# A change to a kernel

A Trainium2 kernel in Tile. Each change is traced through the code before it is run; then its result is given, and at the end why.

## The inputs

From the reference program:

~~~python
D_MODEL = 2048
BATCH = 1
SEQ = 256
DEPTH = 1
N_MEM = 256
HG_HEADS = 16
HG_KDIM = 128
HG_VDIM = 128
D_HG = HG_HEADS * HG_KDIM
D_HG_V = HG_HEADS * HG_VDIM
M2_HEADS = 32
M2_HEADDIM = 64
D_M2 = M2_HEADS * M2_HEADDIM
M2_GROUPS = 8
M2_DSTATE = 128
M2_CONV = 4
D_XBC = D_M2 + 2 * M2_GROUPS * M2_DSTATE
CHUNK = 64
XA_HEADS = 4
XA_HEADDIM = D_MODEL // XA_HEADS
D_FF = 5632
FFN_CONV = 3
NORM_EPS = 1e-6
M2_NORM_EPS = 1e-5
LB_FLOOR = 1e-30
IN_SPLITS = (D_HG, D_HG, D_HG_V, D_HG_V, D_M2, D_XBC, M2_HEADS, D_MODEL, D_MODEL)
N_IN = D_HG + D_HG + D_HG_V + D_HG_V + D_M2 + D_XBC + M2_HEADS + D_MODEL + D_MODEL
kernel_name = "hybrid_hgrn2_mamba2_gated_xattn_convglu"
_drawn_inputs = setup_inputs
def setup_inputs(seed: int = 0) -> dict:
    key = jax.random.key(seed)
    ks = jax.random.split(key, 32)
    L = DEPTH
    f32 = jnp.float32
    def nrm(k, shape, scale):
        return jax.random.normal(k, shape, f32) * scale
    dt0 = jnp.exp(jax.random.uniform(ks[8], (L, M2_HEADS), f32) * (math.log(0.1) - math.log(0.001))
                  + math.log(0.001))
    return {
        "x": nrm(ks[0], (BATCH, SEQ, D_MODEL), 1.0),
        "mem": nrm(ks[1], (BATCH, N_MEM, D_MODEL), 1.0),
        "mix_norm_g": 1.0 + nrm(ks[2], (L, D_MODEL), 0.02),
        "w_in": nrm(ks[3], (L, D_MODEL, N_IN), D_MODEL ** -0.5),
        "hg_lb_logits": 1.0 + nrm(ks[4], (L, D_HG), 0.3),
        "hg_norm_g": 1.0 + nrm(ks[5], (L, D_HG_V), 0.02),
        "m2_conv_w": nrm(ks[6], (L, M2_CONV, D_XBC), M2_CONV ** -0.5),
        "m2_conv_b": nrm(ks[7], (L, D_XBC), 0.02),
        "m2_dt_bias": dt0 + jnp.log(-jnp.expm1(-dt0)),
        "m2_A_log": jnp.log(jax.random.uniform(ks[9], (L, M2_HEADS), f32, 1.0, 16.0)),
        "m2_D": 1.0 + nrm(ks[10], (L, M2_HEADS), 0.1),
        "m2_norm_g": 1.0 + nrm(ks[11], (L, D_M2), 0.02),
        "w_branch_hg": nrm(ks[12], (L, D_HG_V, D_MODEL), D_HG_V ** -0.5),
        "w_branch_m2": nrm(ks[13], (L, D_M2, D_MODEL), D_M2 ** -0.5),
        "w_out": nrm(ks[14], (L, D_MODEL, D_MODEL), D_MODEL ** -0.5),
        "mem_norm_g": 1.0 + nrm(ks[15], (D_MODEL,), 0.02),
        "xa_norm_g": 1.0 + nrm(ks[16], (L, D_MODEL), 0.02),
        "xa_wq": nrm(ks[17], (L, D_MODEL, D_MODEL), D_MODEL ** -0.5),
        "xa_wkv": nrm(ks[18], (L, D_MODEL, 2 * D_MODEL), D_MODEL ** -0.5),
        "xa_wo": nrm(ks[19], (L, D_MODEL, D_MODEL), D_MODEL ** -0.5),
        "ffn_norm_g": 1.0 + nrm(ks[20], (L, D_MODEL), 0.02),
        "ffn_w_up": nrm(ks[21], (L, D_MODEL, 2 * D_FF), D_MODEL ** -0.5),
        "ffn_conv_w": nrm(ks[22], (L, FFN_CONV, D_FF), FFN_CONV ** -0.5),
        "ffn_conv_b": nrm(ks[23], (L, D_FF), 0.02),
        "ffn_w_down": nrm(ks[24], (L, D_FF, D_MODEL), D_FF ** -0.5),
        "final_norm_g": 1.0 + nrm(ks[25], (D_MODEL,), 0.02),
    }
def setup_inputs(seed=0):
    import zlib
    import numpy as np
    out = dict(_drawn_inputs(seed))
    spreads = {}
    factors = {'hg_norm_g': 5.746,
     'm2_conv_b': 4.096,
     'm2_norm_g': 6.069,
     'mem_norm_g': 8.0,
     'xa_norm_g': 8.0,
     'ffn_norm_g': 4.325,
     'ffn_conv_b': 6.233,
     'final_norm_g': 2.725}
    for name, (base, spread) in spreads.items():
        noise = np.random.default_rng([zlib.crc32(name.encode()), seed]).standard_normal(out[name].shape)
        drawn = base * np.exp(spread * noise) if base else spread * noise
        out[name] = __import__('jax').numpy.asarray(drawn.astype(out[name].dtype))
    for name, factor in factors.items():
        out[name] = (out[name] * factor).astype(out[name].dtype)
    return out
~~~

## The kernel

This version passes the check below. Parts that the changes do not touch are left out, as marked.

~~~python
from contextlib import ExitStack
import numpy as np
import concourse.bass as bass
import concourse.tile as tile
from concourse import mybir
from concourse._compat import with_exitstack
F32 = mybir.dt.float32
F32R = mybir.dt.float32r
I32 = mybir.dt.int32
U8 = mybir.dt.uint8
AF = mybir.ActivationFunctionType
ALU = mybir.AluOpType
AX = mybir.AxisListType
PSUM = bass.MemoryType.PSUM
DRAM = bass.MemoryType.DRAM
P = 128
T = 256
D = 2048
KD = D // P
FF = 5632
KF = FF // P
HEADS = 16
GROUPS = 8
EPS = 1e-6
M2_EPS = 1e-5
LN2 = 0.6931471805599453
LEVELS = (1, 2, 4, 8, 16, 32, 64)
PCOLS = {}
_off = 0
for _n, _w in (("mem_g", KD), ("mix_g", KD), ("xa_g", KD), ("ffn_g", KD),
               ("hg_g", KD), ("m2_g", KD), ("lb", KD), ("m2_cw", 128), ("m2_cb", 32),
               ("m2_d", KD), ("f_cw", KF * 3), ("f_cb", KF), ("dtb", 1), ("alog", 1)):
    PCOLS[_n] = (_off, _w)
    _off += _w
NPAR = _off
SMALL = 5
B = 32
NS = 6
NST = 7
def down_steps(half):
    rest = list(range(NST, KF // 2))
    if half:
        rest = rest[-4:] + rest[:-4]
    steps = []
    for s in range(NST):
        steps += [(False, rest.pop(0)) for _ in range(2 if s < NST - 1 else 1)] + [(True, s)]
    return steps + [(False, k) for k in rest]
MASKW = SMALL * B
CONSTW = P + T + P + B
@with_exitstack
def hybrid_trunk(ctx, tc, xT, memT, par, cst, msk, w_k0, w_ka, w_va, w_hg, w_hv, w_ghg, w_bhg, w_dt,
                 w_m2, w_gm2, w_bm2, w_out, w_q, w_o, w_up, w_dn, fin_g, outT):
    nc = tc.nc
    V, S, G, PE = nc.vector, nc.scalar, nc.gpsimd, nc.tensor
    cp = ctx.enter_context(tc.tile_pool(name="cp", bufs=1))
    dp = ctx.enter_context(tc.tile_pool(name="dp", bufs=1, space=DRAM))
    big = ctx.enter_context(tc.tile_pool(name="big", bufs=1))
    wp = ctx.enter_context(tc.tile_pool(name="wp", bufs=3))
    pj = ctx.enter_context(tc.tile_pool(name="pj", bufs=4, space=PSUM))
    pl = ctx.enter_context(tc.tile_pool(name="pl", bufs=2, space=PSUM))
    pm_ = ctx.enter_context(tc.tile_pool(name="pmisc", bufs=2, space=PSUM))
    pin = []
    def mm(*args, **kwargs):
        ins = PE.matmul(*args, **kwargs)
        if pin:
            tc.keep_in_program_order(ins)
# ... lines 67 to 76 left out
    NF = 2
# ... lines 78 to 88 left out
    sums = {len(order) - KF + KF // 2 * i + j for i in range(2)
            for j, (seven, _) in enumerate(down_steps(i)) if seven}
    AHEAD = 2
    WB = 5
    ready = []
    state = {"issued": 0, "used": 0}
    def halves(w, c, d):
        raw, cols, parts = w
        half = (cols // 256) * 128
        a, b = (0, half) if c < half else (half, cols)
        if c == a:
            hi = wp.tile([P, 1024], F32R, name="hi", bufs=WB)
            lo = wp.tile([P, 1024], F32R, name="lo", bufs=WB)
            parts.append((a, b, hi, lo))
        _, _, hi, lo = parts[-1]
        S.copy(out=hi[:, c - a:d - a], in_=raw[:, c:d])
        V.tensor_tensor(out=lo[:, c - a:d - a], in0=raw[:, c:d],
                        in1=hi[:, c - a:d - a].bitcast(F32), op=ALU.subtract)
    def fetch(pool=wp, name="raw", bufs=3):
        src = order[state["issued"]]
        state["issued"] += 1
        w = (pool.tile([P, 2048], F32, name=name, bufs=bufs), src.shape[1], [])
        return src, w
    def issue():
        seven = state["issued"] in sums
        src, w = fetch()
        cols = w[1]
        nc.sync.dma_start(out=w[0][:, 0:cols], in_=src)
        if seven:
            ready.append(seven_forms(w[0]))
            return
        half = (cols // 256) * 128
        halves(w, 0, half)
        halves(w, half, cols)
        ready.append(w[2])
    def seven_forms(raw):
        b11, b22, b12, b21 = [raw[:, 512 * i:512 * (i + 1)] for i in range(4)]
        forms = []
        def both(c, d):
            hi = wp.tile([P, 1024], F32R, name="hi", bufs=WB)
            lo = wp.tile([P, 1024], F32R, name="lo", bufs=WB)
            S.copy(out=hi[:, 0:d - c], in_=raw[:, c:d])
            V.tensor_tensor(out=lo[:, 0:d - c], in0=raw[:, c:d], in1=hi[:, 0:d - c].bitcast(F32),
                            op=ALU.subtract)
            forms.extend((hi[:, i:i + 512], lo[:, i:i + 512]) for i in range(0, d - c, 512))
        both(0, 1024)
        G.dma_start(out=b11, in_=b12, accum_op=ALU.add)
        G.dma_start(out=b12, in_=b22, accum_op=ALU.add)
        G.dma_start(out=b22, in_=b11, accum_op=ALU.add)
        both(0, 1024)
        both(1024, 2048)
        G.dma_start(out=b21, in_=b22, accum_op=ALU.add)
        both(1536, 2048)
        return forms
    background = []
    def step():
        pin.append(True)
        for gen in list(background):
            if next(gen, False) is False:
                background.remove(gen)
        pin.pop()
    def drain():
        while background:
            step()
    def pause(n):
        for _ in range(n):
            yield True
    def prefetch(ahead):
        while state["issued"] < min(state["used"] + ahead, len(order)):
            issue()
    def weights():
        step()
        prefetch(1 + AHEAD)
        state["used"] += 1
        parts = ready.pop(0)
        return parts if state["used"] - 1 in sums else viewer(parts)
    def viewer(parts):
        def view(j, width):
            for a, b, hi, lo in parts:
                if a <= j * width < b:
                    o = j * width - a
                    return hi[:, o:o + width], lo[:, o:o + width]
        return view
    def hl_run(ps, parts, first, last):
        n = len(parts) - 1
        for i, (wh, _, hl) in enumerate(parts):
            mm(ps, lhsT=wh, rhs=hl, start=first and i == 0, stop=False)
        for i, (_, wl, hl) in enumerate(parts):
            mm(ps[:, 0:T], lhsT=wl, rhs=hl[:, 0:T], start=False, stop=last and i == n)
    def mm_run(ps, w, items, first, last):
        hl_run(ps, [(*w(j, P), hl) for j, hl in items], first, last)
    def project(hl):
        w = weights()
        ps = pj.tile([P, 512], F32, name="proj")
        mm_run(ps, w, [(k, hl[:, k, :]) for k in range(KD)], True, True)
        return ps
    def project_tok(hl):
        ps = [pj.tile([P, 512], F32, name="proj") for _ in range(2)]
        for i in range(4):
            w = weights()
            for j in range(4):
                k = 4 * i + j
                wh, wl = w(j, 512)
                for g in range(2):
                    x1 = hl[:, k, g * P:(g + 1) * P]
                    x2 = hl[:, k, T + g * P:T + (g + 1) * P]
                    mm(ps[g], lhsT=x1, rhs=wh, start=(k == 0), stop=False)
                    mm(ps[g], lhsT=x1, rhs=wl, start=False, stop=False)
                    mm(ps[g], lhsT=x2, rhs=wh, start=False, stop=(k == KD - 1))
        return ps
    def join(pool, ps, out):
        tmp = pool.tile([P, T], F32, name="jt", bufs=2)
        S.copy(out=tmp, in_=ps[:, T:2 * T])
        V.tensor_tensor(out=out, in0=ps[:, 0:T], in1=tmp, op=ALU.add)
    def join_add(pool, ps, res, out):
        tmp = pool.tile([P, T], F32, name="jt", bufs=2)
        V.tensor_tensor(out=out, in0=ps[:, 0:T], in1=res, op=ALU.add)
        S.copy(out=tmp, in_=ps[:, T:2 * T])
        V.tensor_tensor(out=out, in0=out, in1=tmp, op=ALU.add)
    def split_scaled(dst, src, g):
        S.activation(out=dst[:, 0:T], in_=src, func=AF.Copy, scale=g)
        V.scalar_tensor_tensor(out=dst[:, T:2 * T], in0=src, scalar=g, in1=dst[:, 0:T].bitcast(F32),
                               op0=ALU.mult, op1=ALU.subtract)
    def split(dst, src):
        S.copy(out=dst[..., 0:T], in_=src)
        V.tensor_tensor(out=dst[..., T:2 * T], in0=src, in1=dst[..., 0:T].bitcast(F32), op=ALU.subtract)
    def rsqrt(out, ps, scale, eps_t):
        S.activation(out=out, in_=ps, func=AF.Ln, bias=eps_t, scale=scale)
        S.activation(out=out, in_=out, func=AF.Exp, scale=-0.5)
    def sumsq(pool, acc, src, first):
        if first:
            S.activation(out=acc, in_=src, func=AF.Square)
        else:
            sq = pool.tile([P, T], F32, name="sq", bufs=2)
            S.activation(out=sq, in_=src, func=AF.Square)
            V.tensor_tensor(out=acc, in0=acc, in1=sq, op=ALU.add)
    def row_rsqrt(pool, out, acc):
        ps = pm_.tile([P, 512], F32, name="misc")
        mm(ps[:, 0:T], lhsT=ones, rhs=acc, start=True, stop=True)
        rsqrt(out, ps[:, 0:T], 1.0 / D, eps_t)
    def col_rsqrt(out, acc):
        ps = pm_.tile([P, 512], F32, name="misc")
        for g in range(2):
            mm(ps[:, g:g + 1], lhsT=acc[:, g * P:(g + 1) * P], rhs=ones[:, 0:1],
                      start=True, stop=True)
        rsqrt(out, ps[:, 0:2], 1.0 / D, eps_t)
    s1 = big.tile([P, KD, 512], F32R, name="s1")
    s2 = big.tile([P, KD, 512], F32R, name="s2")
    par_t = cp.tile([P, NPAR], F32, name="par_t")
    cst_t = cp.tile([P, CONSTW], F32, name="cst_t")
    msk_t = cp.tile([P, MASKW], U8, name="msk_t")
    ones = cp.tile([P, P], F32, name="ones")
    eps_t = cp.tile([P, 1], F32, name="eps_t")
    eps2_t = cp.tile([P, 1], F32, name="eps2_t")
# ... lines 243 to 245 left out
    def pc(name, i=0, n=1):
        o, _ = PCOLS[name]
        return par_t[:, o + i:o + i + n]
    eye = cst_t[:, 0:P]
    smask = cst_t[:, P:P + T]
    tri = cst_t[:, P + T:P + T + P]
    eyeb = cst_t[:, P + T + P:CONSTW]
    kT_d = dp.tile([P, KD, T], F32, name="kT_d")
    h2_d = dp.tile([P, KD, T], F32, name="h2_d")
    cum_d = dp.tile([32, T], F32, name="cum_d")
    r_mc = cp.tile([P, 2], F32, name="r_mc")
    with tc.tile_pool(name="st", bufs=1) as st:
        mraw = st.tile([P, KD, T], F32, name="mraw")
        xraw = big.tile([P, KD, T], F32, name="h")
        mski = st.tile([P, MASKW], I32, name="mski")
        macc = st.tile([P, T], F32, name="macc")
        xacc = st.tile([P, T], F32, name="xacc")
        r_mb = st.tile([P, T], F32, name="r_mb")
        r_xb = st.tile([P, T], F32, name="r_xb")
        nc.scalar.dma_start(out=par_t[:, 0:7 * KD], in_=par[:, 0:7 * KD])
        nc.scalar.preload_act_table_set("natural_log_exp_and_others")
        wps = pm_.tile([P, 512], F32, name="misc")
        for _ in range(8):
            mm(wps[:, 0:P], lhsT=ones, rhs=ones, start=True, stop=True)
        pss = [pj.tile([P, 512], F32, name="proj") for _ in range(4)] \
            + [pl.tile([P, 512], F32, name="lev") for _ in range(NS - 4)]
        W = NS * P
        def first_block(k, raw):
            split_scaled(s1[:, k, :], mraw[:, k, :], pc("mem_g", k))
            hi = wp.tile([P, 1024], F32R, name="hi", bufs=WB)
            lo = wp.tile([P, 1024], F32R, name="lo", bufs=WB)
            for c, d in ((0, W // 2), (W // 2, W)) if k < 2 else ((0, W),):
                S.copy(out=hi[:, c:d], in_=raw[:, c:d])
                V.tensor_tensor(out=lo[:, c:d], in0=raw[:, c:d], in1=hi[:, c:d].bitcast(F32),
                                op=ALU.subtract)
            sumsq(st, macc, mraw[:, k, :], k == 0)
            return hi, lo
        def column(n, k):
            c = slice(n * P, (n + 1) * P)
            return parts[k][0][:, c], parts[k][1][:, c], s1[:, k, :]
        parts = {}
        for kk in range(KD // 2):
            raw = st.tile([P, 2 * W], F32, name="raw0", bufs=4)
            if kk == 0:
                for k in range(2):
                    nc.sync.dma_start(out=mraw[:, k, :], in_=memT[:, k, :])
                    nc.sync.dma_start(out=raw[:, k * W:(k + 1) * W],
                                      in_=w_k0[kk, :, k * W:(k + 1) * W])
            else:
                nc.sync.dma_start(out=mraw[:, 2 * kk:2 * kk + 2, :], in_=memT[:, 2 * kk:2 * kk + 2, :])
                nc.sync.dma_start(out=raw, in_=w_k0[kk])
            for i in range(2):
                k = 2 * kk + i
                parts[k] = first_block(k, raw[:, i * W:(i + 1) * W])
                if k < KD - 4:
                    cols = [column(n, k) for n in range(NS)]
                    for n, (wh, _, hl) in enumerate(cols):
                        mm(pss[n], lhsT=wh, rhs=hl, start=k == 0, stop=False)
                    for n, (_, wl, hl) in enumerate(cols):
                        mm(pss[n][:, 0:T], lhsT=wl, rhs=hl[:, 0:T], start=False, stop=False)
        for n in range(NS):
            hl_run(pss[n], [column(n, k) for k in range(KD - 4, KD)], False, True)
        prefetch(AHEAD)
        for n in range(KD):
            ps = pss[n] if n < len(pss) else project(s1)
            if n == 0:
                row_rsqrt(st, r_mb, macc)
                col_rsqrt(r_mc, macc)
            if n == 0:
                for k in range(0, KD, 4):
                    nc.sync.dma_start(out=xraw[:, k:k + 4, :], in_=xT[:, k:k + 4, :])
            if n == 8:
                nc.sync.dma_start(out=par_t[:, 7 * KD:NPAR], in_=par[:, 7 * KD:NPAR])
                nc.sync.dma_start(out=cst_t, in_=cst)
                nc.sync.dma_start(out=mski, in_=msk)
            if NS <= n < NS + 4:
                for k in range(4 * (n - NS), 4 * (n - NS) + 4):
# ... lines 323 to 325 left out
            if n >= 10:
                for k in range((n - 10) * KD // 6, (n - 9) * KD // 6):
                    u = st.tile([P, T], F32, name="u", bufs=2)
# ... lines 329 to 331 left out
            kt = st.tile([P, T], F32, name="kt", bufs=2)
# ... lines 333 to 335 left out
        V.tensor_copy(out=msk_t, in_=mski)
        lb = st.tile([P, 4, KD], F32, name="lb")
        V.tensor_tensor(out=lb[:, 0], in0=pc("lb", 0, KD), in1=pc("lb", 0, KD), op=ALU.subtract)
        S.activation(out=lb[:, 0], in_=lb[:, 0], func=AF.Exp)
        V.reciprocal(out=lb[:, 1], in_=lb[:, 0])
        V.tensor_tensor(out=lb[:, 0], in0=lb[:, 0], in1=lb[:, 1], op=ALU.mult)
        V.tensor_tensor(out=lb[:, 1], in0=lb[:, 0], in1=lb[:, 0], op=ALU.subtract)
        qsc = cp.tile([P, KD], F32, name="qsc")
        V.tensor_scalar(out=qsc, in0=lb[:, 1], scalar1=-(P ** -0.5), scalar2=P ** -0.5,
                        op0=ALU.mult, op1=ALU.add)
        V.tensor_scalar(out=lb[:, 2], in0=lb[:, 1], scalar1=1e-30, scalar2=2.0 ** 60,
                        op0=ALU.max, op1=ALU.mult)
        S.activation(out=lb[:, 3], in_=lb[:, 2], func=AF.Ln)
        lnl = cp.tile([P, KD], F32, name="lnl")
        nlnl = cp.tile([P, KD], F32, name="nlnl")
        V.tensor_scalar(out=lnl, in0=lb[:, 3], scalar1=-60.0 * LN2, scalar2=None, op0=ALU.add)
        V.tensor_scalar(out=nlnl, in0=lnl, scalar1=-1.0, scalar2=None, op0=ALU.mult)
    pm = big.tile([P, 2, D], F32, name="h")
    mx = ctx.enter_context(ExitStack())
    mp = mx.enter_context(tc.tile_pool(name="mp", bufs=1))
    ab = [mp.tile([P, 3 * P], F32, name=f"a{i}") for i in range(2)]
    for a in ab:
        G.memset(a, 0.0)
    ones_r = mp.tile([P, P], F32R, name="ones_r")
    V.tensor_copy(out=ones_r, in_=ones)
    def softplus_neg_abs(x, w, absolute=False):
        if not absolute:
            S.activation(out=w, in_=x, func=AF.Abs)
            x = w
        S.activation(out=w, in_=x, func=AF.Exp, scale=-1.0)
        S.activation(out=w, in_=w, func=AF.Ln, bias=1.0)
    def free(t, off, dims):
        return bass.AP(t.tensor, t.offset + off, [list(t.ap[0])] + [list(d) for d in dims])
    vtok = {}
    def hg_project(h):
        if h % 4 == 0:
            ps = project_tok(s2)
            v = mp.tile([P, 2, 512], F32, name="vc", bufs=2)
# ... lines 374 to 377 left out
        kq = mp.tile([P, 2, T], F32, name="kq", bufs=2)
        zz = mp.tile([P, 2, T], F32, name="sz", bufs=2)
        ps = project(s2)
        tmp = mp.tile([P, T], F32, name="jt", bufs=2)
        S.activation(out=tmp, in_=ps[:, T:2 * T], func=AF.Copy, scale=qsc[:, h:h + 1])
        V.scalar_tensor_tensor(out=kq[:, 1, :], in0=ps[:, 0:T], scalar=qsc[:, h:h + 1], in1=tmp,
                               op0=ALU.mult, op1=ALU.add)
# ... lines 385 to 389 left out
    def hg_scan(h, kq, zz, v):
        hv = (h % 4) * P
        w = mp.tile([P, 3, T], F32, name="w", bufs=1)
        S.activation(out=w[:, 0:2, :], in_=zz, func=AF.Abs)
        S.activation(out=w[:, 2, :], in_=zz[:, 0, :], func=AF.Abs, bias=nlnl[:, h:h + 1])
        softplus_neg_abs(w, w, absolute=True)
        lf = mp.tile([P, T], F32, name="lf", bufs=1)
        V.tensor_scalar(out=lf, in0=zz[:, 0, :], scalar1=lnl[:, h:h + 1], scalar2=0.0,
                        op0=ALU.max, op1=ALU.min)
        V.tensor_tensor(out=lf, in0=lf, in1=w[:, 0, :], op=ALU.subtract)
        V.tensor_tensor(out=lf, in0=lf, in1=w[:, 2, :], op=ALU.add)
        bb = mp.tile([P, 2, T], F32, name="bb", bufs=1)
        V.tensor_tensor_scan(out=bb[:, 1, :], data0=smask, data1=lf, initial=0.0,
                             op0=ALU.mult, op1=ALU.add)
        S.mul(out=bb[:, 0, :], in_=bb[:, 1, :], mul=-1.0)
        t = mp.tile([P, T], F32, name="t", bufs=1)
        V.scalar_tensor_tensor(out=t, in0=zz[:, 0, :], scalar=0.0, in1=w[:, 0, :],
                               op0=ALU.max, op1=ALU.add)
        S.activation(out=kq[:, 0, :], in_=t, func=AF.Exp, scale=-1.0)
        so = mp.tile([P, T], F32, name="ho", bufs=4)
        V.scalar_tensor_tensor(out=so, in0=zz[:, 1, :], scalar=0.0, in1=w[:, 1, :],
                               op0=ALU.min, op1=ALU.subtract)
        S.activation(out=so, in_=so, func=AF.Exp)
        ql = mp.tile([P, T // B, B + B // 2], F32, name="ql", bufs=1)
        q1 = ql[:, :, B:B + B // 2]
        S.copy(out=ql[:, :, 0:B], in_=kq[:, 1, :].rearrange("p (b t) -> p b t", t=B))
        S.activation(out=q1, in_=free(lf, 1, [(B, T // B), (2, B // 2)]), func=AF.Exp)
        e = [mp.tile([P, 3, T], F32, name=f"e{j}", bufs=1) for j in range(2)]
# ... lines 418 to 426 left out
        ec = mp.tile([P, T], F32, name="ec", bufs=1)
        S.activation(out=ec[:, 0:P], in_=bb[:, 0, 0:P], func=AF.Exp, bias=bb[:, 1, P - 1:P])
        S.activation(out=ec[:, P:T], in_=bb[:, 1, P:T], func=AF.Exp)
        yield True
        V.tensor_tensor(out=q1, in0=q1, in1=free(kq, T + 1, [(B, T // B), (2, B // 2)]), op=ALU.mult)
# ... lines 432 to 437 left out
        V.tensor_tensor(out=ecv, in0=ecv, in1=free(kq, 0, [(T + P, 2), (1, P)]), op=ALU.mult)
        yield from pause(2)
        a = ab[h % 2]
        lp = pl.tile([P, 512], F32, name="lev")
        ep = pl.tile([P, 512], F32, name="lev")
# ... lines 443 to 467 left out
        S.copy(out=a[:, P:2 * P], in_=ep[:, 0:P])
        sm = mp.tile([P, 2, B], F32, name="sm", bufs=1)
        l0 = lp[:, 0:2 * W1].rearrange("p (g t) -> p g t", g=2)
        V.tensor_tensor(out=sm, in0=l0[:, :, 0:B], in1=free(eyeb, 0, [(0, 2), (1, B)]), op=ALU.mult)
        V.copy_predicated(out=sm[:, :, 1:B:2], mask=free(msk_t, 1, [(0, 2), (2, B // 2)]),
                          data=l0[:, :, B:W1])
# ... lines 474 to 489 left out
        ps = pm_.tile([P, 512], F32, name="misc")
        mm(ps[:, 0:T], lhsT=v[:, 0, hv:hv + P], rhs=a[:, 0:T], start=True, stop=False)
        mm(ps[:, P:T], lhsT=v[:, 1, hv:hv + P], rhs=a[:, T:3 * P], start=False, stop=True)
        V.tensor_tensor(out=so, in0=ps[:, 0:T], in1=so, op=ALU.mult)
        sq = mp.tile([P, T], F32, name="sq", bufs=1)
        S.activation(out=sq, in_=so, func=AF.Square)
        sqs = mp.tile([P, 2 * T], F32R, name="sqs", bufs=1)
        split(sqs, sq)
        yield from pause(gap)
        ps = pm_.tile([P, 512], F32, name="misc")
# ... lines 500 to 502 left out
        r = mp.tile([P, T], F32, name="r", bufs=1)
        rsqrt(r, ps[:, 0:T], 1.0 / P, eps_t)
        V.scalar_tensor_tensor(out=so, in0=so, scalar=pc("hg_g", h), in1=r,
                               op0=ALU.mult, op1=ALU.mult)
        split(yh[:, h, :], so)
    yh = big.tile([P, KD, 512], F32R, name="s1")
    for h in range(HEADS):
        background.append(hg_scan(h, *hg_project(h)))
    dt_tok = cp.tile([P, 2, 32], F32, name="dt_tok")
    cum_tok = cp.tile([P, 2, 32], F32, name="cum_tok")
    def m2_dt():
        ps = project(s2)
        raw = mp.tile([P, T], F32, name="t", bufs=1)
        join(mp, ps, raw)
        V.tensor_scalar(out=raw[0:32], in0=raw[0:32], scalar1=pc("dtb")[0:32], scalar2=None,
                        op0=ALU.add)
        w = mp.tile([P, T], F32, name="lf", bufs=1)
        softplus_neg_abs(raw[0:32], w[0:32])
        V.scalar_tensor_tensor(out=raw[0:32], in0=raw[0:32], scalar=0.0, in1=w[0:32],
                               op0=ALU.max, op1=ALU.add)
        an = mp.tile([P, 1], F32, name="sq", bufs=1)
        S.activation(out=an[0:32], in_=pc("alog")[0:32], func=AF.Exp)
        V.tensor_scalar(out=w[0:32], in0=raw[0:32], scalar1=an[0:32], scalar2=-1.0,
                        op0=ALU.mult, op1=ALU.mult)
        one = mp.tile([P, T], F32, name="ec", bufs=1)
        V.memset(one[0:32], 1.0)
        cum = mp.tile([P, T], F32, name="ho", bufs=4)
        V.tensor_tensor_scan(out=cum[0:32], data0=one[0:32], data1=w[0:32], initial=0.0,
                             op0=ALU.mult, op1=ALU.add)
        nc.sync.dma_start(out=cum_d, in_=cum[0:32])
        ps = pm_.tile([P, 512], F32, name="misc")
# ... lines 534 to 537 left out
        V.tensor_copy(out=dt_tok, in_=ps[:, 0:64].rearrange("p (g h) -> p g h", g=2))
        V.tensor_copy(out=cum_tok, in_=ps[:, 64:128].rearrange("p (g h) -> p g h", g=2))
    def m2_chunk(g, i):
        return 2 * g + i if i < 2 else (16 + g if i == 2 else 24 + g)
    def m2_project(g):
        sz = mp.tile([P, 6, T], F32, name="sz", bufs=2)
        cb = mp.tile([P, 4, T], F32, name="vc", bufs=2)
        nc.sync.dma_start(out=cb, in_=cum_d[4 * g:4 * g + 4, :].partition_broadcast(P))
        for i in range(4):
            c = m2_chunk(g, i)
            ps = project(s2)
            raw = mp.tile([P, T], F32, name="t", bufs=1)
# ... lines 550 to 561 left out
    def m2_scan(g, sz, cb):
        S.activation(out=sz, in_=sz, func=AF.Silu)
        lm = [mp.tile([P, 2, 3 * P], F32, name=f"e{j}", bufs=1) for j in range(2)]
# ... lines 565 to 576 left out
        ps = pm_.tile([P, 512], F32, name="misc")
# ... lines 578 to 580 left out
        own = [(2 * P, 2), (1, P)]
        V.tensor_tensor(out=free(cbm, 0, own), in0=free(ps, 0, own),
                        in1=free(tri, 0, [(0, 2), (1, P)]), op=ALU.mult)
        S.copy(out=cbm[:, P:T], in_=ps[:, P:T])
# ... lines 585 to 587 left out
        tp = pl.tile([P, 512], F32, name="lev")
# ... lines 589 to 592 left out
        xd = mp.tile([P, 2, T], F32, name="bb", bufs=1)
        V.tensor_tensor(out=xd.rearrange("p q (h c) -> p q h c", c=64),
                        in0=tp.rearrange("p (q h c) -> p q h c", q=2, c=64),
                        in1=free(dt_tok, 4 * g, [(32, 2), (1, 4), (0, 64)]), op=ALU.mult)
        yield True
        yp = pm_.tile([P, 512], F32, name="misc")
# ... lines 599 to 605 left out
        y = mp.tile([P, 2, T], F32, name="kq", bufs=2)
# ... lines 607 to 609 left out
        V.tensor_tensor(out=y, in0=y, in1=sz[:, 4:6, :], op=ALU.mult)
        sq = mp.tile([P, 2, T], F32, name="bb", bufs=1)
        S.activation(out=sq, in_=y, func=AF.Square)
        V.tensor_tensor(out=sq[:, 0, :], in0=sq[:, 0, :], in1=sq[:, 1, :], op=ALU.add)
# ... lines 614 to 616 left out
        ps = pm_.tile([P, 512], F32, name="misc")
        mm(ps[:, 0:T], lhsT=ones, rhs=sq[:, 0, :], start=True, stop=True)
        r = mp.tile([P, T], F32, name="r", bufs=1)
# ... lines 620 to 624 left out
    def gate():
        ps = project_tok(s2)
        sg = mp.tile([P, 2, 512], F32, name="sz", bufs=2)
        for g in range(2):
            S.activation(out=sg[:, g, :], in_=ps[g], func=AF.Sigmoid)
        return sg
    m2_dt()
    scan = m2_scan(0, *m2_project(0))
    for c in range(4):
        sg = gate()
        if c == 3:
            background.append(scan)
        ps = project_tok(yh)
        for g in range(2):
            V.tensor_tensor(out=pm[:, g, c * 512:(c + 1) * 512], in0=ps[g], in1=sg[:, g, :], op=ALU.mult)
    ym = big.tile([P, KD, 512], F32R, name="s1")
    for g in range(1, GROUPS):
        background.append(m2_scan(g, *m2_project(g)))
    def turn(c):
        for j in range(2):
            tp = pl.tile([P, 512], F32, name="lev")
            for i in range(2):
                for g in range(2):
                    n = 4 * c + 2 * j + i
                    ins = PE.transpose(tp[:, i * T + g * P:i * T + (g + 1) * P],
                                       pm[:, g, n * P:(n + 1) * P], eye)
                    tc.keep_in_program_order(ins)
            split(mg[:, 4 * c + 2 * j:4 * c + 2 * j + 2, :], tp.rearrange("p (n t) -> p n t", n=2))
    def turn_later(c, steps):
        yield from pause(steps)
        turn(c)
    sgs = [gate() for c in range(NF)]
    for c in range(4):
        if c == 2:
            mg = big.tile([P, KD, 512], F32R, name="s2")
            background.append(turn_later(0, 2))
        elif c == 3:
            background += [turn_later(1, 1), turn_later(2, 2)]
        ps = project_tok(ym)
        sg = sgs[c]
        for g in range(2):
            V.tensor_tensor(out=sg[:, g, :], in0=ps[g], in1=sg[:, g, :], op=ALU.mult)
            o = pm[:, g, c * 512:(c + 1) * 512]
            V.tensor_tensor(out=o, in0=o, in1=sg[:, g, :], op=ALU.add)
        if c + NF < 4:
            sgs.append(gate())
    drain()
    background.append(turn_later(3, 1))
    mx.close()
    xp = ctx.enter_context(ExitStack())
    ap = xp.enter_context(tc.tile_pool(name="ap", bufs=1))
    h1 = big.tile([P, KD, T], F32, name="h")
    u2 = big.tile([P, KD, 512], F32R, name="s1")
    acc = ap.tile([P, T], F32, name="acc", bufs=1)
    pss = [pj.tile([P, 512], F32, name="proj") for _ in range(4)]
# ... lines 680 to 685 left out
    for n in range(KD):
        if n % 2 == 0:
            xr = ap.tile([P, 2, T], F32, name="xr", bufs=2)
            nc.sync.dma_start(out=xr, in_=xT[:, n:n + 2, :])
        ps = pss[n] if n < 4 else project(mg)
        join_add(ap, ps, xr[:, n % 2, :], h1[:, n, :])
        split_scaled(u2[:, n, :], h1[:, n, :], pc("xa_g", n))
        sumsq(ap, acc, h1[:, n, :], n == 0)
    r_qc = ap.tile([P, 2], F32, name="r_qc")
    col_rsqrt(r_qc, acc)
    qs_c = ap.tile([P, 2], F32, name="qs_c")
    V.tensor_scalar(out=qs_c, in0=r_qc, scalar1=512.0 ** -0.5, scalar2=None, op0=ALU.mult)
    m2s = big.tile([P, KD, 512], F32R, name="s2")
    pTs = []
    def attend(h, qT, kT):
        yield True
        prs = []
        for g in range(2):
            ps = pm_.tile([P, 512], F32, name="misc")
            hl_run(ps, [(qT[:, c, g * P:(g + 1) * P], qT[:, c, T + g * P:T + (g + 1) * P],
                         kT[:, c, :]) for c in range(4)], True, True)
            pr = ap.tile([P, T], F32, name="pr", bufs=2)
            join(ap, ps, pr)
            mxv = ap.tile([P, 4], F32, name="mxv", bufs=2)
# ... lines 710 to 715 left out
            V.tensor_scalar(out=pr, in0=pr, scalar1=mxv[:, 3:4], scalar2=None, op0=ALU.mult)
            prs.append(pr)
        yield True
        pT = ap.tile([P, 2, 512], F32R, name="pT", bufs=4)
        for g in range(2):
            tp = pl.tile([P, 512], F32, name="lev")
            for m in range(2):
                PE.transpose(tp[:, m * P:(m + 1) * P], prs[g][:, m * P:(m + 1) * P], eye)
            tv = tp[:, 0:T].rearrange("p (m t) -> p m t", m=2)
            hi = pT[:, :, g * P:(g + 1) * P]
            S.copy(out=hi, in_=tv)
            V.tensor_tensor(out=pT[:, :, T + g * P:T + (g + 1) * P], in0=tv, in1=hi.bitcast(F32),
                            op=ALU.subtract)
        pTs.append(pT)
    def weigh(h, v):
        for c in range(4):
            cs = slice(c * P, (c + 1) * P)
            ps = pm_.tile([P, 512], F32, name="misc")
            hl_run(ps, [(v[:, 2 * m, cs], v[:, 2 * m + 1, cs], pTs[h][:, m, :]) for m in range(2)],
                   True, True)
            o = ap.tile([P, T], F32, name="o", bufs=2)
            join(ap, ps, o)
            split(oh[:, 4 * h + c, :], o)
            if c == 1:
                yield True
    for h in range(4):
        kr = ap.tile([P, 4, T], F32, name="kr", bufs=1)
        nc.sync.dma_start(out=kr, in_=kT_d[:, 4 * h:4 * h + 4, :])
        kT = ap.tile([P, 4, 512], F32R, name="kH", bufs=2)
        S.copy(out=kT[:, :, 0:T], in_=kr)
        V.tensor_tensor(out=kT[:, :, T:2 * T], in0=kr, in1=kT[:, :, 0:T].bitcast(F32),
                        op=ALU.subtract)
        qT = ap.tile([P, 4, 512], F32R, name="qT", bufs=1)
        for c in range(4):
            k = 4 * h + c
            if c % 2 == 0:
                mr = ap.tile([P, 2, T], F32, name="xr", bufs=2)
                nc.sync.dma_start(out=mr, in_=memT[:, k:k + 2, :])
            ps = project(u2)
            q = ap.tile([P, T], F32, name="o", bufs=2)
            join(ap, ps, q)
            split(qT[:, c, :], q)
            split_scaled(m2s[:, k, :], mr[:, c % 2, :], pc("mem_g", k))
        background.append(attend(h, qT, kT))
    oh = big.tile([P, KD, 512], F32R, name="s1")
    for h in range(4):
        ps = project_tok(m2s)
        v = ap.tile([P, 4, 512], F32R, name="kH", bufs=2)
        for m in range(2):
            r = r_mc[:, m:m + 1]
            S.activation(out=v[:, 2 * m, :], in_=ps[m], func=AF.Copy, scale=r)
            V.scalar_tensor_tensor(out=v[:, 2 * m + 1, :], in0=ps[m], scalar=r,
                                   in1=v[:, 2 * m, :].bitcast(F32), op0=ALU.mult, op1=ALU.subtract)
        background.append(weigh(h, v))
    drain()
    u3 = big.tile([P, KD, 512], F32R, name="s2")
    acc = ap.tile([P, T], F32, name="acc", bufs=1)
    for n in range(KD):
        ps = project(oh)
        join_add(ap, ps, h1[:, n, :], h1[:, n, :])
        nc.sync.dma_start(out=h2_d[:, n, :], in_=h1[:, n, :])
        split_scaled(u3[:, n, :], h1[:, n, :], pc("ffn_g", n))
        sumsq(ap, acc, h1[:, n, :], n == 0)
    r_f = cp.tile([P, T], F32, name="r_f")
    row_rsqrt(ap, r_f, acc)
    xp.close()
    fp = ctx.enter_context(tc.tile_pool(name="fp", bufs=1))
    ha = fp.tile([P, KF - 24, 512], F32R, name="ha")
    hb = big.tile([P, 8, 512], F32R, name="h")
    hc = big.tile([P, KD, 512], F32R, name="s1")
# ... lines 786 to 788 left out
    fu = fx.enter_context(tc.tile_pool(name="fu", bufs=1))
    for c in range(KF):
        ps = project(u3)
        g = fu.tile([P, T], F32, name="g", bufs=1)
        join(fu, ps, g)
        V.tensor_tensor(out=g, in0=g, in1=r_f, op=ALU.mult)
        gc = fu.tile([P, T], F32, name="gc", bufs=2)
        S.activation(out=gc, in_=g, func=AF.Identity, bias=pc("f_cb", c), scale=pc("f_cw", 3 * c + 2))
        for s in range(1, 3):
            V.scalar_tensor_tensor(out=gc[:, s:T], in0=g[:, 0:T - s],
                                   scalar=pc("f_cw", 3 * c + 2 - s), in1=gc[:, s:T],
                                   op0=ALU.mult, op1=ALU.add)
        S.activation(out=gc, in_=gc, func=AF.Gelu)
        V.tensor_tensor(out=gc, in0=gc, in1=r_f, op=ALU.mult)
        ps = project(u3)
        up = fu.tile([P, T], F32, name="up", bufs=1)
        join(fu, ps, up)
        V.tensor_tensor(out=gc, in0=gc, in1=up, op=ALU.mult)
        split(hid[c], gc)
    fx.close()
    fd = ctx.enter_context(tc.tile_pool(name="fd", bufs=1))
    xs = big.tile([P, NST, 3, 256], F32R, name="s2")
    def inputs(k, g):
        return hid[k][:, g * P:(g + 1) * P], hid[k][:, T + g * P:T + (g + 1) * P]
    def input_forms(s):
        k = 2 * s
        tmp = fd.tile([P, 4, 512], F32, name="c")
        a, d = ha[:, k:k + 2, 0:T], ha[:, k:k + 2, T:2 * T]
        V.tensor_tensor(out=tmp[:, 0:2, 0:T], in0=a.bitcast(F32), in1=d.bitcast(F32), op=ALU.add)
        a11, a21, a12, a22 = [tmp[:, i, j * P:(j + 1) * P] for i in range(2) for j in range(2)]
        y1, x2, x4, y3 = [tmp[:, 2, j * P:(j + 1) * P] for j in range(4)]
        for out, p, q in ((y1, a21, a22), (x2, a11, y1), (x4, a12, x2), (y3, a21, a11)):
            V.tensor_tensor(out=out, in0=p, in1=q, op=ALU.subtract)
        three = tmp[:, 2, 0:3 * P].rearrange("p (j t) -> p j t", j=3)
        S.copy(out=xs[:, s, :, 0:P], in_=three)
        V.tensor_tensor(out=xs[:, s, :, P:2 * P], in0=three, in1=xs[:, s, :, 0:P].bitcast(F32),
                        op=ALU.subtract)
        S.copy(out=ha[:, k, P:T], in_=y3)
        V.tensor_tensor(out=ha[:, k, T + P:2 * T], in0=y3, in1=ha[:, k, P:T].bitcast(F32),
                        op=ALU.subtract)
    def mm_tok(ps, x, w, start=False, stop=False):
        mm(ps, lhsT=x[0], rhs=w[0], start=start, stop=False)
        mm(ps, lhsT=x[0], rhs=w[1], start=False, stop=False)
        mm(ps, lhsT=x[1], rhs=w[0], start=False, stop=stop)
    rows = outT.rearrange("(g p) c -> p g c", p=P)
    ss = fd.tile([P, 2, 4], F32, name="ss")
    cs, gr = [], []
    for i in range(2):
        steps = down_steps(i)
        acc = [pj.tile([P, 512], F32, name="proj") for _ in range(4)]
        own = [pl.tile([P, 512], F32, name="lev") for _ in range(2)] \
            + [pm_.tile([P, 512], F32, name="misc") for _ in range(2)]
        if i:
            acc, own = own, acc
        gr.append(fd.tile([P, 1024], F32, name="gr"))
        nc.sync.dma_start(out=gr[i], in_=fin_g[i:i + 1, :].partition_broadcast(P))
        for j, (seven, q) in enumerate(steps):
            last = i == 1 and j >= len(steps) - 2
            if i == 0:
                for s in range(NST):
                    if j == 3 * s:
                        input_forms(s)
            w = weights()
            if last and j < len(steps) - 1:
                held = w, q
            elif last:
                for b in range(4):
                    for x, p in (held, (w, q)):
                        for k in range(2):
                            mm_tok(acc[b], inputs(2 * p + k, b // 2), x(2 * k + b % 2, 512),
                                   stop=p == q and k == 1)
            elif seven:
                y1, x2, x4 = [(xs[:, q, n, 0:P], xs[:, q, n, P:2 * P]) for n in range(3)]
                a11, y3 = inputs(2 * q, 0), inputs(2 * q, 1)
                a12, a22 = inputs(2 * q + 1, 0), inputs(2 * q + 1, 1)
                one = dict(start=q == 0, stop=q == NST - 1)
                mm_tok(own[0], a11, w[0], **one)
                mm_tok(acc[1], x4, w[1])
                mm_tok(own[1], y1, w[2], **one)
                mm_tok(own[2], x2, w[3], **one)
                mm_tok(own[3], y3, w[4], **one)
                mm_tok(acc[0], a12, w[5])
                mm_tok(acc[2], a22, w[6])
            else:
                for k in range(2):
                    for b in range(4):
                        mm_tok(acc[b], inputs(2 * q + k, b // 2), w(2 * k + b % 2, 512),
                               start=j == 0 and k == 0, stop=j == len(steps) - 1 and k == 1)
            if j % 4 == 0 and j < 16:
                hr = fd.tile([P, 2, T], F32, name="hr")
                nc.sync.dma_start(out=hr, in_=h2_d[:, 8 * i + j // 2:8 * i + j // 2 + 2, :])
                for n in (j // 2, j // 2 + 1):
                    for g in range(2):
                        o = n % 4 * P
                        mm(acc[2 * g + n // 4][:, o:o + P], lhsT=hr[:, n % 2, g * P:(g + 1) * P],
                           rhs=eye, start=False, stop=False)
            if seven and q == NST - 1:
                c = fd.tile([P, 4, 512], F32, name="c") if i == 0 else \
                    big.tile([P, 4, 512], F32, name="h")
                cs.append(c)
                if i == 0:
                    with tc.tile_critical():
                        nc.scalar.preload_act_table_set("natural_log_exp_and_others")
                        S.copy(out=c[:, 0, :], in_=own[0])
                else:
                    S.copy(out=c[:, 0, :], in_=own[0])
                V.tensor_tensor(out=c[:, 2, :], in0=own[2], in1=c[:, 0, :], op=ALU.subtract)
                V.tensor_tensor(out=c[:, 1, :], in0=own[1], in1=c[:, 2, :], op=ALU.add)
                V.tensor_tensor(out=c[:, 2, :], in0=own[3], in1=c[:, 2, :], op=ALU.add)
                V.tensor_tensor(out=c[:, 3, :], in0=own[1], in1=c[:, 2, :], op=ALU.add)
        for b in range(4):
            g, n = b // 2, b % 2
            V.tensor_tensor(out=c[:, b, :], in0=acc[b], in1=c[:, b, :],
                            op=ALU.subtract if b == 2 else ALU.add)
            S.activation(out=acc[b], in_=c[:, b, :], func=AF.Square,
                         accum_out=ss[:, g, 2 * i + n:2 * i + n + 1])
            V.tensor_tensor(out=c[:, b, :], in0=c[:, b, :], in1=gr[i][:, n * 512:n * 512 + 512],
                            op=ALU.mult)
            if i == 1 and n == 1:
                r = fd.tile([P, 2], F32, name="r", bufs=2)
                V.tensor_reduce(out=r[:, 0:1], in_=ss[:, g, :], axis=AX.X, op=ALU.add)
                rsqrt(r[:, 1:2], r[:, 0:1], 1.0 / D, eps_t)
                one, two = cs[0][:, 2 * g:2 * g + 2, :], c[:, 2 * g:2 * g + 2, :]
                V.tensor_scalar(out=two[:, 0, :], in0=two[:, 0, :], scalar1=r[:, 1:2], scalar2=None,
                                op0=ALU.mult)
                nc.sync.dma_start(out=rows[:, g, 1024:1536], in_=two[:, 0, :])
                S.activation(out=two[:, 1, :], in_=two[:, 1, :], func=AF.Copy, scale=r[:, 1:2])
                nc.scalar.dma_start(out=rows[:, g, 1536:2048], in_=two[:, 1, :])
                V.tensor_scalar(out=one, in0=one, scalar1=r[:, 1:2], scalar2=None, op0=ALU.mult)
                nc.sync.dma_start(out=rows[:, g, 0:1024].rearrange("p (n c) -> p n c", n=2), in_=one)
def _cols(w):
    k, n = w.shape
    return np.ascontiguousarray(
        w.reshape(k // P, P, n // P, P).transpose(2, 1, 0, 3)).reshape(n // P, P, k)
def _toks(w):
    k, n = w.shape
    return np.ascontiguousarray(
        w.reshape(4, k // (4 * P), P, n // 512, 512).transpose(3, 0, 2, 1, 4)
    ).reshape(n // 512, 4, P, 2048)
def _vec(v):
    return np.asarray(v).reshape(-1, P).T
def _tokens(x):
    return np.ascontiguousarray(np.asarray(x).reshape(T, KD, P).transpose(2, 1, 0))
def _layout(inp):
    f = np.float32
    w_in = inp["w_in"][0]
    cut = lambda a, n: w_in[:, a:a + n]
    hg = np.stack([_cols(cut(0, 2048)), _cols(cut(2048, 2048)), _cols(cut(6144, 2048))], 1)
    z = _cols(cut(8192, 2048)).reshape(GROUPS, 2, P, 2048)
    xs = _cols(cut(10240, 2048)).reshape(GROUPS, 2, P, 2048)
    b = _cols(cut(12288, 1024))[:, None]
    c = _cols(cut(13312, 1024))[:, None]
    dt = np.zeros((D, P), f)
    dt[:, :32] = cut(14336, 32)
    wkv = inp["xa_wkv"][0]
    ka = _cols(wkv[:, :D])
    k0 = ka[:NS].reshape(NS, P, KD // 2, 2, P).transpose(2, 1, 3, 0, 4)
    up = _cols(inp["ffn_w_up"][0])
    out = _cols(inp["w_out"][0])
    out[:4] = out[:4].reshape(2, 2, P, 2, 1024).transpose(3, 0, 2, 1, 4).reshape(4, P, 2048)
    dn = inp["ffn_w_down"][0].reshape(KF // 2, 2, P, 2, 2, 512).transpose(3, 0, 1, 4, 2, 5)
    dn = np.stack([np.stack([dn[i, q][[0, 1, 0, 1], [0, 1, 1, 0]] if seven else
                             dn[i, q].reshape(4, P, 512) for seven, q in down_steps(i)])
                   for i in range(2)])
    par = np.zeros((P, NPAR), f)
    def put(name, a):
        o, w = PCOLS[name]
        par[:a.shape[0], o:o + w] = a
    put("mix_g", _vec(inp["mix_norm_g"][0]))
    put("mem_g", _vec(inp["mem_norm_g"]))
    put("xa_g", _vec(inp["xa_norm_g"][0]))
    put("ffn_g", _vec(inp["ffn_norm_g"][0]))
    put("hg_g", _vec(inp["hg_norm_g"][0]))
    put("m2_g", _vec(inp["m2_norm_g"][0]))
    put("lb", _vec(inp["hg_lb_logits"][0]))
    put("m2_cw", inp["m2_conv_w"][0].T.reshape(32, P, 4).transpose(1, 0, 2).reshape(P, 128))
    put("m2_cb", _vec(inp["m2_conv_b"][0]))
    put("m2_d", _vec(np.repeat(inp["m2_D"][0], 64)))
    put("f_cw", inp["ffn_conv_w"][0].T.reshape(KF, P, 3).transpose(1, 0, 2).reshape(P, KF * 3))
    put("f_cb", _vec(inp["ffn_conv_b"][0]))
    put("dtb", inp["m2_dt_bias"][0].reshape(32, 1))
    put("alog", inp["m2_A_log"][0].reshape(32, 1))
    i = np.arange(P)
    cst = np.zeros((P, CONSTW), f)
    cst[:, 0:P] = np.eye(P, dtype=f)
    cst[:, P:P + T] = 1.0
    cst[:, P + P] = 0.0
    tri = (i[:, None] <= i[None, :]).astype(f)
    cst[:, P + T:P + T + P] = tri
    cst[:, P + T + P:] = np.tile(np.eye(B, dtype=f), (P // B, 1))
    s, t = (i % B)[:, None], np.arange(B)[None, :]
    msk = np.concatenate([(s // (2 * w) == t // (2 * w)) & (s % (2 * w) < w) & (t % (2 * w) >= w)
                          for w in LEVELS[:SMALL]], 1).astype(np.int32)
    return {
        "xT": _tokens(inp["x"]), "memT": _tokens(inp["mem"]), "par": par, "cst": cst, "msk": msk,
        "w_k0": np.ascontiguousarray(k0).reshape(KD // 2, P, 2 * NS * P), "w_ka": ka[NS:], "w_va": _toks(wkv[:, D:]),
        "w_hg": hg, "w_hv": _toks(cut(4096, 2048)), "w_ghg": _toks(cut(14368, 2048)),
        "w_bhg": _toks(inp["w_branch_hg"][0]), "w_dt": _cols(dt),
        "w_m2": np.concatenate([xs, b, c, z], 1), "w_gm2": _toks(cut(16416, 2048)),
        "w_bm2": _toks(inp["w_branch_m2"][0]), "w_out": out,
        "w_q": _cols(inp["xa_wq"][0]), "w_o": _cols(inp["xa_wo"][0]),
        "w_up": np.stack([up[:KF], up[KF:]], 1),
        "w_dn": np.ascontiguousarray(dn.transpose(0, 1, 3, 2, 4)).reshape(2, KF // 2, P, 2048),
        "fin_g": np.asarray(inp["final_norm_g"], f).reshape(2, 1024),
    }
def kernel(**inputs):
    import concourse.bacc as _bacc
    from concourse.bass_utils import run_bass_kernel_spmd as _run
    arrays = _layout({k: np.asarray(v) for k, v in inputs.items()})
    nc = _bacc.Bacc("TRN2", target_bir_lowering=False, num_devices=1)
    args, feed = [], {}
    for name, a in arrays.items():
        feed[f"in_{name}"] = np.ascontiguousarray(a)
        args.append(nc.dram_tensor(f"in_{name}", a.shape, mybir.dt.from_np(a.dtype),
                                   kind="ExternalInput").ap())
    out = nc.dram_tensor("out", (T, D), F32, kind="ExternalOutput").ap()
    with tile.TileContext(nc) as tc:
        hybrid_trunk(tc, *args, out)
    r = _run(nc, [feed], core_ids=[0])
    return np.asarray(r.results[0]["out"]).reshape(1, T, D)
~~~

## The check

Each version is built for the chip and then run in the instruction-level simulator with its race detector on. The run must end, and the outputs must be finite and agree with the reference within bounds. A version can fail by a data race, a semaphore race, a deadlock, NaN or inf, wrong values, a read of memory that it has not written, or a refusal by the build. The simulator fills memory that was never written with NaN and refuses most reads of bytes that still belong to an earlier tile. Tile gives a tile its slot at its first write; tiles of one tag take their slots in the order in which the code first writes them, while other ready work may be reordered; a deadlock over slots is found when the kernel is built.

## Change 1, to the kernel above

~~~diff
--- before.py
+++ after.py
@@ -36,14 +36,14 @@
 SMALL = 5
 B = 32
 NS = 6
-NST = 7
+NST = 8
 def down_steps(half):
     rest = list(range(NST, KF // 2))
     if half:
         rest = rest[-4:] + rest[:-4]
     steps = []
-    for s in range(NST):
-        steps += [(False, rest.pop(0)) for _ in range(2 if s < NST - 1 else 1)] + [(True, s)]
+    for s, ordinary in enumerate((2, 2, 2, 1, 2, 1, 1, 1)):
+        steps += [(False, rest.pop(0)) for _ in range(ordinary)] + [(True, s)]
     return steps + [(False, k) for k in rest]
 MASKW = SMALL * B
 CONSTW = P + T + P + B
@@ -113,33 +113,37 @@
         seven = state["issued"] in sums
         src, w = fetch()
         cols = w[1]
+        if seven:
+            ready.append(seven_forms(src, w[0]))
+            return
         nc.sync.dma_start(out=w[0][:, 0:cols], in_=src)
-        if seven:
-            ready.append(seven_forms(w[0]))
-            return
         half = (cols // 256) * 128
         halves(w, 0, half)
         halves(w, half, cols)
         ready.append(w[2])
-    def seven_forms(raw):
-        b11, b22, b12, b21 = [raw[:, 512 * i:512 * (i + 1)] for i in range(4)]
-        forms = []
-        def both(c, d):
+    extra = []
+    def seven_forms(src, raw):
+        b11 = extra[0].tile([P, 512], F32, name="b11")
+        nc.sync.dma_start(out=raw[:, 0:1536], in_=src[:, 0:1536])
+        nc.sync.dma_start(out=raw[:, 1536:2048], in_=src[:, 0:512])
+        nc.sync.dma_start(out=b11, in_=src[:, 1536:2048])
+        G.dma_start(out=raw[:, 0:512], in_=src[:, 1536:2048], accum_op=ALU.add)
+        G.dma_start(out=raw[:, 1536:2048], in_=src[:, 512:1024], accum_op=ALU.add)
+        def both(part):
+            cols = part.shape[-1]
             hi = wp.tile([P, 1024], F32R, name="hi", bufs=WB)
             lo = wp.tile([P, 1024], F32R, name="lo", bufs=WB)
-            S.copy(out=hi[:, 0:d - c], in_=raw[:, c:d])
-            V.tensor_tensor(out=lo[:, 0:d - c], in0=raw[:, c:d], in1=hi[:, 0:d - c].bitcast(F32),
+            S.copy(out=hi[:, 0:cols], in_=part)
+            V.tensor_tensor(out=lo[:, 0:cols], in0=part, in1=hi[:, 0:cols].bitcast(F32),
                             op=ALU.subtract)
-            forms.extend((hi[:, i:i + 512], lo[:, i:i + 512]) for i in range(0, d - c, 512))
-        both(0, 1024)
-        G.dma_start(out=b11, in_=b12, accum_op=ALU.add)
-        G.dma_start(out=b12, in_=b22, accum_op=ALU.add)
-        G.dma_start(out=b22, in_=b11, accum_op=ALU.add)
-        both(0, 1024)
-        both(1024, 2048)
-        G.dma_start(out=b21, in_=b22, accum_op=ALU.add)
-        both(1536, 2048)
-        return forms
+            return [(hi[:, i:i + 512], lo[:, i:i + 512]) for i in range(0, cols, 512)]
+        b11, = both(b11)
+        t1, b22 = both(raw[:, 0:1024])
+        V.tensor_tensor(out=raw[:, 512:1024], in0=raw[:, 0:512], in1=raw[:, 512:1024], op=ALU.add)
+        b21, t3 = both(raw[:, 1024:2048])
+        V.tensor_tensor(out=raw[:, 1024:1536], in0=raw[:, 512:1024], in1=raw[:, 1024:1536], op=ALU.add)
+        t2, t4 = both(raw[:, 512:1536])
+        return [b11, b22, t1, t2, t3, b21, t4]
     background = []
     def step():
         pin.append(True)
@@ -807,6 +811,7 @@
         split(hid[c], gc)
     fx.close()
     fd = ctx.enter_context(tc.tile_pool(name="fd", bufs=1))
+    extra.append(fd)
     xs = big.tile([P, NST, 3, 256], F32R, name="s2")
     def inputs(k, g):
         return hid[k][:, g * P:(g + 1) * P], hid[k][:, T + g * P:T + (g + 1) * P]
@@ -845,9 +850,8 @@
         for j, (seven, q) in enumerate(steps):
             last = i == 1 and j >= len(steps) - 2
             if i == 0:
-                for s in range(NST):
-                    if j == 3 * s:
-                        input_forms(s)
+                if j % 2 == 0 and j < 2 * NST:
+                    input_forms(j // 2)
             w = weights()
             if last and j < len(steps) - 1:
                 held = w, q
@@ -863,11 +867,11 @@
                 a12, a22 = inputs(2 * q + 1, 0), inputs(2 * q + 1, 1)
                 one = dict(start=q == 0, stop=q == NST - 1)
                 mm_tok(own[0], a11, w[0], **one)
+                mm_tok(own[1], y1, w[2], **one)
                 mm_tok(acc[1], x4, w[1])
-                mm_tok(own[1], y1, w[2], **one)
+                mm_tok(acc[0], a12, w[5])
+                mm_tok(own[3], y3, w[4], **one)
                 mm_tok(own[2], x2, w[3], **one)
-                mm_tok(own[3], y3, w[4], **one)
-                mm_tok(acc[0], a12, w[5])
                 mm_tok(acc[2], a22, w[6])
             else:
                 for k in range(2):
@@ -947,7 +951,7 @@
     out = _cols(inp["w_out"][0])
     out[:4] = out[:4].reshape(2, 2, P, 2, 1024).transpose(3, 0, 2, 1, 4).reshape(4, P, 2048)
     dn = inp["ffn_w_down"][0].reshape(KF // 2, 2, P, 2, 2, 512).transpose(3, 0, 1, 4, 2, 5)
-    dn = np.stack([np.stack([dn[i, q][[0, 1, 0, 1], [0, 1, 1, 0]] if seven else
+    dn = np.stack([np.stack([dn[i, q][[0, 1, 1, 0], [1, 1, 0, 0]] if seven else
                              dn[i, q].reshape(4, P, 512) for seven, q in down_steps(i)])
                    for i in range(2)])
     par = np.zeros((P, NPAR), f)
~~~

### Trace

1. Hunks in order.
 - `NST = 8`, and `down_steps` with the tuple (2,2,2,1,2,1,1,1): schedule of 22 steps per half, `sums`, `xs` shape.
 - `issue`: the seven branch moves ahead of the plain DMA into `raw`.
 - `seven_forms(src, raw)`: new tag `b11` in `fd`, five DMAs (three SP, two Pool accumulate), four `both` calls on tags `hi`/`lo`, two in-place VectorE adds.
 - `extra.append(fd)` after the pool opens.
 - `input_forms(j // 2)` on even j below 16.
 - Matmul order inside a seven step: banks `own[0..3]`, `acc[0..2]`.
 - `_layout`: block order of seven weights in `w_dn`.

2. Schedule. `rest` is 8..21, 14 entries. The tuple sums to 12, leaving 2 tail entries; 12+8+2 = 22 = KF//2, so `np.stack` and `sums` keep their shapes. Seven steps fall at j = 2, 5, 8, 10, 13, 15, 17, 19; ordinary tail at 20, 21. In half 1 `rest` is 18..21, 8..17, so the tail is q = 16, 17, ordinary as the `held` branch requires. Step 0 is ordinary, so `start=j == 0 and k == 0` still opens every `acc` bank, and j = 21 carries the stop.

3. Block order. `dn[i, q]` has indices [kk, n] first. The new lists give (0,1), (1,1), (1,0), (0,0): b12, b22, b21, b11 in 512-column pieces. The printed transpose `(0, 1, 3, 2, 4)` puts the block after P, so `src[:, 0:512]` is b12 and `src[:, 1536:2048]` is b11. The part of `_layout` concerned is visible.

4. Arithmetic. Old forms: w0 = b11, w1 = b22, w2 = b11+b12, w3 = b11+b12+b22, w4 = b12+b22, w5 = b21, w6 = sum of all four. New: raw receives b12, b22, b21, b12. The first accumulate makes raw[0:512] = b12+b11 = t1. The second adds `src[:, 512:1024]` (b22) to b12: t3 = b12+b22. After `both(raw[:, 0:1024])`, the add puts t1+b22 = t2 in 512:1024. After `both(raw[:, 1024:2048])`, the next add puts t2+b21 = t4 in 1024:1536. The return `[b11, b22, t1, t2, t3, b21, t4]` matches w0..w6 entry by entry, and the uses keep their indices.

5. Can an accumulate meet raw before the plain copy has landed? The Trainium skill's DMA page says an accumulate reads its destination and writes later, that nothing holds the bytes between, and that only the completion semaphore orders two DMAs. Tile records write-after-write on `raw` and generates that wait for `G.dma_start(... accum_op=ALU.add)` after `nc.sync.dma_start(out=raw[:, 0:1536]...)` and the 1536:2048 copy. The two accumulates touch disjoint columns. The same page ties accumulate to the GpSimd queue, which is the one used; dtypes are F32 both sides, so there is no cast. The source is a read-only input.

6. In-place adds. Could `V.tensor_tensor(out=raw[:, 512:1024]...)` overwrite b22 while the S.copy of `both(raw[:, 0:1024])` still reads it? That is a WAR on one tile across ScalarE and VectorE, which Tile tracks and waits for. Output and in1 coincide exactly, element for element. Likewise raw[1024:1536] is rewritten only after `both(raw[:, 1024:2048])`, and its in0 is the t2 just written. All inputs start at partition 0.

7. `b11` existence. `extra[0]` is empty until `fd` opens: can a seven step be issued earlier? `weights()` issues through index used+2. At the last up-projection item this reaches dn j = 1; j = 2, the first seven, is issued in `weights()` of dn j = 0, after `extra.append(fd)`. It closes by one step. All 512 columns of `b11` are written by the SP DMA before `both(b11)` reads them; `hi[:, 0:512]` alone is written there and alone returned.

8. Slots and deadlock. `hi`/`lo`: four tiles per seven, as before (previously four `both` calls), with five slots. First writes go in code order, so step j's four need only earlier steps' matmuls to finish. `b11` has one slot; sevens at 15, 17, 19 are two apart. The DMA for 17 waits for step 15's `both(b11)`, which waits for `hi` slots freed by steps up to 14. SP work those matmuls need (raw up to 14, `hr` at 12) precedes it in code. `raw`, three slots: step 17 waits for step 14's halves only. No cycle appears.

9. Space in bytes. cp 6560; big 32768+32768+16384 = 81920; wp 24576+20480+20480 = 65536; fp 40960; fd c 8192 + gr 4096 + hr 2048 + ss 32 + r 64 + b11 2048 = 16480. Total 211456, against about 208 KiB = 212992. The attention phase's printed tiles come to 58496 in `ap`, hence 212512 with cp, big and wp, above the new figure and already accepted. `xs` is 8·3·256·4 = 24576, inside the 32768 of `s2`.

10. `input_forms`. Calls at j = 0, 2, ..., 14 give s = 0..7; sevens need them at 2, 5, 8, 10, 13, 15, 17, 19, always later. s = 7 uses ha[14], ha[15], inside 20. The `hid` mapping lines are left out; the printed `ha[:, k:k + 2]` against `inputs(2 * q, ...)` uses the leading positions of `ha`. Overwritten chunk halves (k = 2s up to 14) belong to q < 8, and ordinary steps begin at q = 8, so none reads a y3 as an input. Tag `c`: the last tmp at j = 14 precedes the result `c` at j = 19.

11. PSUM. `one` starts at q = 0 and stops at q = 7, and `own` is read only after that at `q == NST - 1`. The reordered products go to separate one-bank tiles, so no `start` clears another group's bits. In half 1 `own` is the `proj` tag, first written own[0], own[1], own[3], own[2]; four slots, freed by half 0's finals, which come earlier in code. In half 1 `c` takes tag `h` from `hb`; waiting for its readers cannot block them, since no matmul needs `c` first.

12. Forecast. No step leaves a fault standing. The riskiest new access is the accumulate from DRAM onto a freshly copied raw; it is closed by Tile's wait on the WAW pair of step 5. The remaining doubt is error growth from an eighth pair and the left-out `hid` line. The version is expected to pass.

Verdict before the run: it passes the check (chance of passing: 88 in 100).

### Result

The version passed the check. It also gave the right result on a Trainium2 chip.

## Why change 1 passed

A near version deadlocked:

~~~text
DeadlockException: Deadlock detected!
Tile c_20219 (needed by I-20220, InstTensorTensor from kernel.py::824) is waiting for a slot of tag 'c' (without tag= or offset=, a tile's tag is its name) of pool 'fd' (bufs=1); all of that tag's slots are held by c_20176.
Tile hi_21048 (needed by I-21050, InstTensorCopy from kernel.py::104) is waiting for a slot of tag 'hi' (without tag= or offset=, a tile's tag is its name) of pool 'wp' (bufs=5); all of that tag's slots are held by hi_20977, hi_20982, hi_20987, hi_21014, hi_21018.
If the tiles on a line above must be live at the same time, raise bufs= for their tag or give some of them another tag.
[cut]
~~~

From that version to this one:

~~~diff
--- before.py
+++ after.py
@@ -124,6 +124,5 @@
     extra = []
     def seven_forms(src, raw):
-        b11 = extra[0]
-        extra.append(extra.pop(0))
+        b11 = extra[0].tile([P, 512], F32, name="b11")
         nc.sync.dma_start(out=raw[:, 0:1536], in_=src[:, 0:1536])
         nc.sync.dma_start(out=raw[:, 1536:2048], in_=src[:, 0:512])
@@ -813,7 +812,6 @@
     fx.close()
     fd = ctx.enter_context(tc.tile_pool(name="fd", bufs=1))
-    s2 = big.tile([P, KD, 512], F32R, name="s2")
-    xs = s2.rearrange("p n c -> p (n c)")[:, 0:NST * 768].rearrange("p (s n c) -> p s n c", s=NST, n=3)
-    extra.extend(s2[:, KD - 1 - n, :].bitcast(F32) for n in range(3))
+    extra.append(fd)
+    xs = big.tile([P, NST, 3, 256], F32R, name="s2")
     def inputs(k, g):
         return hid[k][:, g * P:(g + 1) * P], hid[k][:, T + g * P:T + (g + 1) * P]
@@ -853,7 +851,6 @@
             last = i == 1 and j >= len(steps) - 2
             if i == 0:
-                for s in range(NST):
-                    if j == 3 * s:
-                        input_forms(s)
+                if j % 2 == 0 and j < 2 * NST:
+                    input_forms(j // 2)
             w = weights()
             if last and j < len(steps) - 1:
~~~

The easiest place to break was tag `c` of `fd` (bufs=1), shared by the `tmp` of `input_forms` and the half-0 result that is kept in `cs`. The result is created in step j = 19, where `q == NST - 1`, and is read until `one = cs[0][...]` at the end of half 1. Every `tmp` must therefore come earlier in the code. `if j % 2 == 0 and j < 2 * NST` makes the last call at j = 14.

The near version kept `if j == 3 * s`. With eight products that gives j = 0, 3, ..., 18, 21. The call at j = 21 comes after the result has taken the slot. The message says so: `c_20219`, needed by the TensorTensor I-20220, waits while `c_20176` holds tag 'c'. That `c_20176` is the half-0 result is likely, since the message gives only its name. The result cannot be freed, because half 1's seven step for q = 7 uses the forms that this stalled call writes. The `hi` line is likely a consequence: held `hi` tiles wait for matmuls behind the stall.

The old timing also placed forms 6 and 7 after their uses at j = 17 and 19; what that would read is not run. The deciding rule, one slot per bufs and Tile's build check for slot cycles, comes from the message and the code.

The trace in hindsight. Step 10 decided it: "the last tmp at j = 14 precedes the result `c` at j = 19", which is the order the near version broke, and it also checked that forms precede uses. Recounted: seven steps at 2, 5, 8, 10, 13, 15, 17, 19; 211456 bytes; `ap` 58496; four `hi` tiles per seven. Step 10 rested on the left-out `hid` mapping, which it said. The pass and the chip run settle the two doubts of step 12: error growth from the eighth pair and that mapping.

To carry over. When a loop count such as `NST` grows, recompute each trip at which a single-slot tag is taken, and check that the last scratch use comes before a long-lived tile of the same tag is first written and before the step that needs its result.
